# A change to a kernel

A Trainium2 kernel in Tile. Each change is traced through the code before it is run; then its result is given, and at the end why.

## The inputs

From the reference program:

~~~python
D_MODEL = 1024
BATCH = 1
SEQ = 256
DEPTH = 1
D_RNN = 1024
RNN_BLOCKS = 16
RNN_BW = D_RNN // RNN_BLOCKS
CONV_W = 4
LRU_C = 8.0
N_HEADS = 16
N_KV = 4
HEAD_DIM = 64
GROUP = N_HEADS // N_KV
WINDOW = 128
BLOCK_Q = 128
Q_DIM = N_HEADS * HEAD_DIM
KV_DIM = N_KV * HEAD_DIM
N_EXPERTS = 32
TOP_K = 4
D_FF = 1024
SWIGLU_LIMIT = 7.0
SWIGLU_ALPHA = 1.702
MOE_BLOCK = 128
EPS = 1e-6
SPLITS = (D_RNN, D_RNN, Q_DIM, KV_DIM, KV_DIM, D_MODEL, D_MODEL)
D_IN = sum(SPLITS)
kernel_name = "hybrid_rglru_swa_sink_moe_block"
_drawn_inputs = setup_inputs
def setup_inputs(seed: int = 0) -> dict:
    key = jax.random.key(seed)
    ks = jax.random.split(key, 24)
    f32 = jnp.float32
    L = DEPTH
    def nrm(k, shape, scale):
        return jax.random.normal(k, shape, f32) * scale
    def gain(k, shape):
        return 1.0 + 0.05 * jax.random.normal(k, shape, f32)
    u = jax.random.uniform(ks[12], (L, D_RNN), f32, 0.9, 0.999)
    sig = u ** (1.0 / LRU_C)
    rg_lambda = jnp.log(sig) - jnp.log1p(-sig)
    return {
        "x": nrm(ks[0], (BATCH, SEQ, D_MODEL), 1.0),
        "c": nrm(ks[1], (BATCH, D_MODEL), 1.0),
        "w_ada": nrm(ks[2], (L, D_MODEL, 6 * D_MODEL), 0.5 * D_MODEL ** -0.5),
        "b_ada": nrm(ks[3], (L, 6 * D_MODEL), 0.02),
        "norm_pre_mix": gain(ks[4], (L, D_MODEL)),
        "norm_post_mix": gain(ks[5], (L, D_MODEL)),
        "norm_pre_ffn": gain(ks[6], (L, D_MODEL)),
        "norm_post_ffn": gain(ks[7], (L, D_MODEL)),
        "w_in": nrm(ks[8], (L, D_MODEL, D_IN), D_MODEL ** -0.5),
        "b_in": nrm(ks[9], (L, D_IN), 0.02),
        "conv_w": nrm(ks[10], (L, CONV_W, D_RNN), CONV_W ** -0.5),
        "conv_b": nrm(ks[11], (L, D_RNN), 0.02),
        "rg_w_a": nrm(ks[13], (L, RNN_BLOCKS, RNN_BW, RNN_BW), RNN_BW ** -0.5),
        "rg_b_a": nrm(ks[14], (L, D_RNN), 0.02),
        "rg_w_x": nrm(ks[15], (L, RNN_BLOCKS, RNN_BW, RNN_BW), RNN_BW ** -0.5),
        "rg_b_x": nrm(ks[16], (L, D_RNN), 0.02),
        "rg_lambda": rg_lambda,
        "attn_sinks": nrm(ks[17], (L, N_HEADS), 0.5),
        "w_o_rnn": nrm(ks[18], (L, D_RNN, D_MODEL), D_RNN ** -0.5),
        "w_o_attn": nrm(ks[19], (L, Q_DIM, D_MODEL), Q_DIM ** -0.5),
        "w_out": nrm(ks[20], (L, D_MODEL, D_MODEL), D_MODEL ** -0.5),
        "router_w": nrm(ks[21], (L, D_MODEL, N_EXPERTS), D_MODEL ** -0.5),
        "router_b": nrm(ks[22], (L, N_EXPERTS), 0.01),
        "moe_w1": nrm(jax.random.fold_in(ks[23], 0), (L, N_EXPERTS, D_MODEL, 2 * D_FF), D_MODEL ** -0.5),
        "moe_b1": nrm(jax.random.fold_in(ks[23], 1), (L, N_EXPERTS, 2 * D_FF), 0.02),
        "moe_w2": nrm(jax.random.fold_in(ks[23], 2), (L, N_EXPERTS, D_FF, D_MODEL), D_FF ** -0.5),
        "moe_b2": nrm(jax.random.fold_in(ks[23], 3), (L, N_EXPERTS, D_MODEL), 0.02),
    }
def setup_inputs(seed=0):
    import zlib
    import numpy as np
    out = dict(_drawn_inputs(seed))
    spreads = {}
    factors = {'norm_post_ffn': 4.123,
     'rg_b_a': 8.0,
     'rg_b_x': 8.0,
     'attn_sinks': 4.331,
     'router_b': 3.359,
     'moe_b1': 8.0,
     'moe_b2': 8.0}
    for name, (base, spread) in spreads.items():
        noise = np.random.default_rng([zlib.crc32(name.encode()), seed]).standard_normal(out[name].shape)
        drawn = base * np.exp(spread * noise) if base else spread * noise
        out[name] = __import__('jax').numpy.asarray(drawn.astype(out[name].dtype))
    for name, factor in factors.items():
        out[name] = (out[name] * factor).astype(out[name].dtype)
    return out
~~~

## The kernel

This version passes the check below. Parts that the changes do not touch are left out, as marked.

~~~python
import math
from contextlib import ExitStack
import concourse.bass as bass
import concourse.tile as tile
from concourse import mybir
from concourse._compat import with_exitstack
F32 = mybir.dt.float32
F32R = mybir.dt.float32r
I32 = mybir.dt.int32
AF = mybir.ActivationFunctionType
OP = mybir.AluOpType
AX = mybir.AxisListType
ENG = mybir.EngineType
P = 128
D = 1024
S = 256
KC = D // P
NH = 16
E = 32
CAP = 64
ROUNDS = ((0, CAP), (64, 32), (96, 64), (160, 64), (224, 32))
EPS = 1e-6
LIMIT = 7.0
ALPHA = 1.702
RING = 16
AGAIN = 6
NEG = -1.0e30
ADA_WITH = {2: 2, 3: 2, 4: 1, 5: 1, 8: 1, 9: 1, 10: 1, 12: 1, 13: 1, 14: 1, 15: 1, 18: 1, 19: 1, 20: 1}
BIG = 3.0e38
VEC = {}
# ... lines 31 to 36 left out
NVEC = _o
ROWS = {"v": (0, 256), "sink": (256, 16), "rb": (272, 32)}
NROW = 304
@with_exitstack
def tile_hybrid_block(ctx: ExitStack, tc: tile.TileContext, x_in, c, vecs, rows, w_ada, w_g1, w_qk, w_v, w_gate,
                      w_bd, w_or, w_oa, w_o, w_router, w1, b1, w2, b2, out):
    nc = tc.nc
    consts = ctx.enter_context(tc.tile_pool(name="consts", bufs=1))
    big = ctx.enter_context(tc.tile_pool(name="big", bufs=1))
    ring = ctx.enter_context(tc.tile_pool(name="ring", bufs=RING))
    sm = ctx.enter_context(tc.tile_pool(name="sm", bufs=2))
    psum = ctx.enter_context(tc.tile_pool(name="psum", bufs=1, space=bass.MemoryType.PSUM))
    before_experts = ExitStack()
    tmp = before_experts.enter_context(tc.tile_pool(name="tmp", bufs=8))
    ctx.enter_context(tc.manual_schedule())
    def wtile(src, shape, queue=nc.sync):
        t = ring.tile([P] + list(shape), F32, name="w", tag="w")
        queue.dma_start(out=t, in_=src)
        return t
    def rtile(shape, name):
        return ring.tile([P] + list(shape), F32, name=name, tag="w")
    def t2(shape=(512,), parts=P, name="t2"):
        return tmp.tile([parts] + list(shape), F32, name=name, tag="t2")
    def bank(tag, shape=(512,), parts=P):
        return psum.tile([parts] + list(shape), F32, name="bank_" + tag, tag=tag, bufs={"p": 3, "a": 5}[tag])
    x = big.tile([P, 2, D], F32, name="x", tag="x")
# ... lines 63 to 67 left out
    wada = [ring.tile([P, 2, D], F32, name="w", tag="w")]
    for n in range(2):
        nc.sync.dma_start(out=wada[0][:, n], in_=w_ada[0, :, n])
    vec = consts.tile([P, NVEC], F32, name="vec")
    nc.scalar.dma_start(out=vec, in_=vecs)
    def v(name, j=None):
        o, w = VEC[name]
        return vec[:, o:o + w] if j is None else vec[:, o + j:o + j + 1]
    small = consts.tile([P, 8], F32, name="small")
# ... lines 77 to 84 left out
    lt = consts.tile([P, 4, 8], F32, name="lt")
# ... lines 86 to 90 left out
    ident = consts.tile([P, P], F32, name="ident")
    nc.vector.tensor_scalar(ident, diff, 0.0, None, op0=OP.is_equal)
    ada = consts.tile([P, 48], F32, name="ada")
    def ada_dot(wt, n, j):
        nc.vector.scalar_tensor_tensor(wt[:, n], wt[:, n], 1.0, sc_, op0=OP.mult, op1=OP.mult,
                                       accum_out=ada[:, j:j + 1])
    def rstd(ss, n):
        r = sm.tile([P, 2], F32, name="rs")
        nc.scalar.activation(r[:, :n], ss, AF.Sqrt, bias=eps, scale=1.0 / D)
        nc.vector.reciprocal(r[:, :n], r[:, :n])
        return r
# ... lines 102 to 112 left out
    scb = consts.tile([P, KC], F32, name="scb")
# ... lines 114 to 117 left out
    am = consts.tile([P, 2, KC], F32, name="am")
    xr = big.tile([P, KC, S + 3], F32, name="xr", tag="A")
    nc.vector.memset(xr[:, :, 0:3], 0.0)
    def split(w, pool=True):
        parts = []
        for h in range(2):
            t = ring.tile([P, 2, D], F32R, name="hl", tag="w")
            c_ = slice(h * D, (h + 1) * D)
            nc.scalar.activation(t[:, 0], w[:, c_], AF.Copy)
            (nc.gpsimd if h and pool else nc.vector).tensor_tensor(t[:, 1], w[:, c_], t[:, 0], op=OP.subtract)
            parts.append((t[:, 0], t[:, 1]))
        return parts
    def mm3(o, w, z, start, stop, **kw):
        nc.tensor.matmul(o, w[1], z[0], start=start, stop=False, **kw)
        nc.tensor.matmul(o, w[0], z[1], start=False, stop=False, **kw)
        nc.tensor.matmul(o, w[0], z[0], start=False, stop=stop, **kw)
    hTh = big.tile([P, KC, S], F32R, name="hTh", tag="h")
    hTl = ring.tile([P, KC, S], F32R, name="hTl", tag="w")
    def split_h(k):
        nc.scalar.activation(hTh[:, k], hT[k], AF.Copy)
        nc.vector.tensor_tensor(hTl[:, k], hT[k], hTh[:, k], op=OP.subtract)
    def lru_scales():
        z, q, p = lt[:, 0], lt[:, 1], lt[:, 2]
        nc.vector.tensor_scalar(q, z, 2.0, None, op0=OP.add)
        nc.vector.reciprocal(q, q)
        nc.vector.tensor_tensor(z, z, q, op=OP.mult)
        nc.vector.tensor_tensor(q, z, z, op=OP.mult)
        nc.vector.tensor_scalar(p, q, 1.0 / 17, None, op0=OP.mult)
        for n in (15, 13, 11, 9, 7, 5, 3):
            nc.vector.scalar_tensor_tensor(p, p, 1.0 / n, q, op0=OP.add, op1=OP.mult)
        nc.vector.scalar_tensor_tensor(p, p, 1.0, z, op0=OP.add, op1=OP.mult)
        nc.vector.tensor_scalar(q, v("lam"), -0.5, 0.0, op0=OP.mult, op1=OP.max)
        nc.vector.tensor_tensor(p, p, q, op=OP.add)
        nc.vector.tensor_scalar(lt[:, 3], p, -16.0, None, op0=OP.mult)
        nc.vector.tensor_scalar(z, p, 16.0, None, op0=OP.mult)
    g1b = [bank("p") for _ in range(3)] + [bank("a") for _ in range(5)]
    PLAIN = 1
    for k in range(KC):
        if k:
            wada.append(wtile(w_ada[k], (2, D)))
            ada_dot(wada[k], 0, k)
            ada_dot(wada[k], 1, 8 + k)
# ... lines 160 to 162 left out
        nc.vector.scalar_tensor_tensor(am[:, 0, k:k + 1], ada[:, 8 + k:9 + k], scb[:, k:k + 1], v("n_pre_mix", k),
                                       op0=OP.add, op1=OP.mult)
        nc.vector.tensor_tensor(am[:, 1, k:k + 1], ada[:, k:k + 1], vec[:, o_ + k:o_ + k + 1], op=OP.add)
        if k == 1:
            lru_scales()
        hT[k] = t2((S,), name="hT")
        nc.vector.tensor_scalar(hT[k], xnT[:, k], am[:, 0, k:k + 1], am[:, 1, k:k + 1], op0=OP.mult, op1=OP.add)
        if k >= PLAIN:
            whl = split(wt)
            split_h(k)
        for f in range(16):
            o = g1b[f // 2][:, (f % 2) * S:(f % 2 + 1) * S]
            fs = slice(f * P, (f + 1) * P)
            if k < PLAIN:
                nc.tensor.matmul(o, wt[:, fs], hT[k], start=k == 0 and f % 2 == 0, stop=False,
                                 skip_group_check=True)
            else:
                mm3(o, [t[:, f % 8 * P:(f % 8 + 1) * P] for t in whl[f // 8]], (hTh[:, k], hTl[:, k]), False, k == KC - 1, skip_group_check=True)
        if 4 <= k < 4 + PLAIN:
            split_h(k - 4)
    iota = consts.tile([P, S], F32, name="iota")
    nc.gpsimd.iota(iota, pattern=[[1, S]], base=0, channel_multiplier=0, allow_small_or_imprecise_dtypes=True)
    nd = t2((P + S,), name="nd")
    nd0, nd1 = nd[:, :P], nd[:, P:]
    nc.gpsimd.iota(nd0, pattern=[[1, P]], base=0, channel_multiplier=-1, allow_small_or_imprecise_dtypes=True)
    nc.gpsimd.affine_select(out=nd0, in_=nd0, pattern=[[-1, P]], compare_op=OP.is_ge, fill=NEG, base=0,
                            channel_multiplier=1)
    nc.gpsimd.iota(nd1, pattern=[[1, S]], base=-P, channel_multiplier=-1, allow_small_or_imprecise_dtypes=True)
    nc.gpsimd.affine_select(out=nd1, in_=nd1, pattern=[[-1, S]], compare_op=OP.is_ge, fill=NEG, base=P,
                            channel_multiplier=1)
    nc.gpsimd.affine_select(out=nd1, in_=nd1, pattern=[[1, S]], compare_op=OP.is_ge, fill=NEG, base=-1,
                            channel_multiplier=-1)
    gr = big.tile([P, KC, S], F32, name="gr", tag="gr")
    qT = big.tile([P, KC, S], F32, name="qT", tag="q")
    kT = big.tile([P, 2, S], F32, name="kT", tag="k")
    vv = big.tile([P, 2, S], F32, name="vv", tag="v")
    nc.vector.tensor_scalar(v("b_q"), v("b_q"), 0.125, None, op0=OP.mult)
    def mm_pair(w, z, mid, late=False):
        b = bank("p", (2, S))
        turns = [(n, k) for n in range(2) for k in range(KC)]
        if late:
            turns.sort(key=lambda nk: nk[1])
        for i, (n, k) in enumerate(turns):
            if i == KC:
                mid()
            mm3(b[:, n], [t[:, k * P:(k + 1) * P] for t in w[n]], [t[:, k] for t in z], k == 0 and (n == 0 or not late),
                k == KC - 1, skip_group_check=True)
        return b
    def mm_v(w, z, mid):
        mid()
        b = bank("p", (2, S))
        for t in range(2):
            for k in range(KC):
                mm3(b[:, t], [u[:, k, t * P:(t + 1) * P] for u in z],
                    [u[:, k % 4 * S:(k % 4 + 1) * S] for u in w[k // 4]], k == 0, k == KC - 1)
        return b
    def ev_k(b):
        for n in range(2):
            nc.scalar.activation(kT[:, n], b[:, n], AF.Identity, bias=v("b_k", n))
    def ev_q(i, b):
        for n in range(2):
            f = 2 * i + n
            nc.scalar.activation(qT[:, f], b[:, n], AF.Identity, bias=v("b_q", f), scale=0.125)
    def ev_v(b):
        nc.vector.tensor_tensor(vv, b, row[:, None, 0:256].to_broadcast([P, 2, S]), op=OP.add)
    mgate = {}
    def ev_gate(i, b):
        if i % 4 == 0:
            mgate[i // 4] = big.tile([P, KC, S], F32, name="mgate", tag="A" if i >= 4 else "sgr")
        for n in range(2):
            f = 2 * (i % 4) + n
            nc.scalar.activation(mgate[i // 4][:, f], b[:, n], AF.Sigmoid if i >= 4 else AF.Identity,
                                 bias=v("b_ga_r" if i >= 4 else "b_ga_a", f))
    late = {}
    def ada_run(j):
        for n in range(2):
            ada_dot(late[j], n, 2 * j + n)
    xcs, U = {}, {}
    def unit(u):
        if u not in U:
            t = rtile((4, 2, S), "rnn")
            U[u] = [t[:, i] for i in range(4)]
        return U[u]
    def conv_start(u):
        xc = xcs[u] = t2((2, S), name="xc")
        for n in range(2):
            f = 2 * u + n
            nc.scalar.activation(xc[:, n], xr[:, f, 0:S], AF.Identity, scale=v("cw0", f), bias=v("cb", f))
    def conv(u):
        xc = xcs[u]
        for n in range(2):
            f = 2 * u + n
            for w in range(1, 4):
                nc.vector.scalar_tensor_tensor(xc[:, n], xr[:, f, w:w + S], v(f"cw{w}", f), xc[:, n],
                                               op0=OP.mult, op1=OP.add)
    def rnn_mm(u):
        xc = xcs[u]
        ba, bx = bank("a", (2, S)), bank("a", (2, S))
        for n in range(2):
            f = 2 * u + n
            for i, b in enumerate((ba, bx)):
                for h in range(2):
                    hs = slice(h * 64, (h + 1) * 64)
                    nc.tensor.matmul(b[hs, n], wbd[hs, i, f], xc[hs, n], start=True, stop=True)
        return ba, bx
    def rnn_gates(u, bb):
        _, r_, i_, a_ = unit(u)
        for n in range(2):
            f = 2 * u + n
            nc.scalar.activation(r_[:, n], bb[0][:, n], AF.Sigmoid, bias=v("rba", f))
            nc.scalar.activation(i_[:, n], bb[1][:, n], AF.Sigmoid, bias=v("rbx", f))
        nc.gpsimd.tensor_tensor(i_, xcs[u], i_, op=OP.mult)
    def gelu(u):
        g = gr[:, 2 * u:2 * u + 2]
        z = unit(u)[0]
        nc.vector.tensor_tensor(z, g, g, op=OP.mult)
        nc.vector.tensor_scalar(z, z, 0.044715, 1.0, op0=OP.mult, op1=OP.add)
        nc.gpsimd.tensor_tensor(z, z, g, op=OP.mult)
    def gelu2(u):
        g, z = gr[:, 2 * u:2 * u + 2], unit(u)[0]
        nc.scalar.activation(z, z, AF.Sigmoid, scale=2.0 * math.sqrt(2.0 / math.pi))
        nc.gpsimd.tensor_tensor(g, z, g, op=OP.mult)
    def decay(u):
        y, r_, i_, a_ = U[u]
        for n in range(2):
            f = 2 * u + n
            nc.scalar.activation(a_[:, n], r_[:, n], AF.Exp, scale=lt[:, 3, f:f + 1])
            nc.scalar.activation(r_[:, n], r_[:, n], AF.Tanh, scale=lt[:, 0, f:f + 1])
    def decay2(u):
        y, r_, i_, a_ = U[u]
        z = t2((2, S))
        nc.vector.tensor_tensor(z, a_, a_, op=OP.mult)
        nc.vector.scalar_tensor_tensor(r_, z, 1.0, r_, op0=OP.add, op1=OP.mult)
    def mult_sqrt(u):
        nc.scalar.activation(U[u][1], U[u][1], AF.Sqrt)
    yr, ya = [], []
    def scan(u):
        y, r_, i_, a_ = U[u]
        nc.vector.memset(r_[:, :, 0:1], 1.0)
        nc.vector.tensor_tensor(i_, i_, r_, op=OP.mult)
        for n in range(2):
            nc.vector.tensor_tensor_scan(y[:, n], a_[:, n], i_[:, n], 0.0, op0=OP.mult, op1=OP.add)
        c_ = slice(2 * u, 2 * u + 2)
        nc.vector.tensor_tensor(y, gr[:, c_], y, op=OP.mult)
    def y_parts(u):
        y, c_ = U[u][0], slice(2 * u, 2 * u + 2)
        if not yr:
            yr.extend(ring.tile([P, KC, S], F32R, name="yr", tag="w") for _ in range(2))
        nc.scalar.activation(yr[0][:, c_], y, AF.Copy)
        nc.vector.tensor_tensor(yr[1][:, c_], y, yr[0][:, c_], op=OP.subtract)
    slopes = [2.0 ** (-8.0 * (h + 1) / NH) for h in range(NH)]
    STEPS = ((0, (0, 1, 2, 3)), (1, (0, 1)), (1, (2, 3)))
    hold, mxs, nms, ess, dens = {}, {}, {}, {}, {}
    def att_mm(pr, st):
        blk, gs = STEPS[st]
        n = P * (blk + 1)
        bb = [bank("a", (len(gs), n)) for _ in range(2)]
        for i, g in enumerate(gs):
            for half in range(2):
                hs = slice(half * 64, (half + 1) * 64)
                nc.tensor.matmul(bb[half][:, i], qT[hs, pr * 4 + g, blk * P:(blk + 1) * P], kT[hs, pr, 0:n],
                                 start=True, stop=True)
        return bb
    def att_tile(pr, half, blk, g0):
        return hold[pr, half][:, blk + g0 // 2].rearrange("p (g n) -> p g n", n=P * (blk + 1))
    def att_max(pr, st, bb):
        if st == 0:
            for half in range(2):
                hold[pr, half] = rtile((3, 512), "att")
            mxs[pr] = sm.tile([P, 2, 8], F32, name="mx")
        blk, gs = STEPS[st]
        n = P * (blk + 1)
        nd = nd0 if blk == 0 else nd1
        for half in range(2):
            t = att_tile(pr, half, blk, gs[0])
            for i, g in enumerate(gs):
                nc.vector.scalar_tensor_tensor(t[:, i], nd[:, :n], slopes[pr * 8 + half * 4 + g], bb[half][:, i],
                                               op0=OP.mult, op1=OP.add)
            nc.vector.tensor_reduce(mxs[pr][:, blk, half * 4 + gs[0]:half * 4 + gs[0] + len(gs)], t, axis=AX.X,
                                    op=OP.max)
        if st == 2:
            skp = row[:, None, 256 + 8 * pr:264 + 8 * pr].to_broadcast([P, 2, 8])
            nms[pr], ess[pr], dens[pr] = [sm.tile([P, 2, 8], F32, name=n_) for n_ in ("nm", "es", "den")]
            nc.vector.tensor_tensor(mxs[pr], mxs[pr], skp, op=OP.max)
            nc.vector.tensor_scalar(nms[pr], mxs[pr], -1.0, None, op0=OP.mult)
            nc.vector.tensor_tensor(ess[pr], nms[pr], skp, op=OP.add)
    def att_exp(pr, half):
        if half == 0:
            nc.scalar.activation(ess[pr], ess[pr], AF.Exp)
        for blk, gs in STEPS:
            t = att_tile(pr, half, blk, gs[0])
            for i, g in enumerate(gs):
                h = half * 4 + g
                nc.scalar.activation(t[:, i], t[:, i], AF.Exp, bias=nms[pr][:, blk, h:h + 1],
                                     accum_out=dens[pr][:, blk, h:h + 1])
    def att_norm(pr, half):
        den = dens[pr][:, :, half * 4:half * 4 + 4]
        nc.vector.tensor_tensor(den, den, ess[pr][:, :, half * 4:half * 4 + 4], op=OP.add)
        nc.vector.reciprocal(den, den)
        for blk, gs in STEPS:
            t = att_tile(pr, half, blk, gs[0])
            nc.gpsimd.tensor_tensor(t, t, den[:, blk, gs[0]:gs[0] + len(gs), None].to_broadcast(list(t.shape)),
                                    op=OP.mult)
    pTs = {}
    def att_turn(pr, blk, kbs):
        for kb in kbs:
            for half in range(2):
                b = bank("a", (4, P))
                for g in range(4):
                    t = att_tile(pr, half, blk, 0 if blk == 0 else g // 2 * 2)
                    gi = g if blk == 0 else g % 2
                    nc.tensor.transpose(b[:, g], t[:, gi, kb * P:(kb + 1) * P], ident)
                pT = pTs[kb, half] = t2((4, P))
                if half == 0:
                    nc.scalar.activation(pT, b, AF.Copy)
                else:
                    nc.vector.tensor_copy(pT, b)
    def att_apply(pr, blk):
# ... lines 381 to 386 left out
        if not ya:
            ya.append(big.tile([P, KC, S], F32R, name="ya", tag="q"))
            ya.append(ring.tile([P, KC, S], F32R, name="ya", tag="w"))
        hi, lo = [t[:, pr * 4:pr * 4 + 4, blk * P:(blk + 1) * P] for t in ya]
        nc.scalar.activation(hi, o, AF.Copy)
        nc.vector.tensor_tensor(lo, o, hi, op=OP.subtract)
    W = [w_qk[i] for i in range(5)] + [w_v] + [w_gate[i] for i in range(8)]
    W += [w_oa[i] for i in range(4)] + [w_or[i] for i in range(4)] + [w_o[i] for i in range(4)]
    NW = len(W)
    w_in_, whl = {}, {}
    loads, rest = [], [*range(8, 12), *range(16, 20), *range(12, 16), *range(20, 24)]
    for i in range(NW):
        loads.append(("w", i))
        for _ in range(ADA_WITH.get(i - 1, 0)):
            loads.append(("a", rest.pop(0)))
    assert not rest
    def load_until(i):
        while loads and (i is None or ("w", i) in loads or loads[0][0] == "a"):
            kind, m = loads.pop(0)
            if kind == "a":
                late[m] = wtile(w_ada[m], (2, D))
            else:
                w_in_[m] = wtile(W[m], (2048,))
    late_work = []
    def AHEAD(i):
        return 2 if i < 12 else 3 if i < 15 else 4
    def step(i, ev, mid=lambda: None):
        if i + 1 < NW:
            whl[i + 1] = split(w_in_[i + 1], i < 24)
        for f in late_work:
            f()
        load_until(min(i + AHEAD(i), NW - 1))
        z = (hTh, hTl) if i < 14 else ya if i < 18 else yr
        if i >= 22:
            late_work.clear()
            return
        b = mm_v(whl.pop(i), z, mid) if i == 5 else mm_pair(whl.pop(i), z, mid, i in (14, 18))
        late_work[:] = [lambda: ev(b)]
    nxt_ada = [m for _, m in loads if _ == "a"]
    def adas(n=1):
        for _ in range(n):
            ada_run(nxt_ada.pop(0))
    load_until(1)
    row = consts.tile([P, NROW], F32, name="row")
    nc.sync.dma_start(out=cb, in_=w_bd)
    nc.sync.dma_start(out=row, in_=bass.AP(tensor=rows.tensor, offset=rows.offset, ap=[[0, P], [1, NROW]]))
    rw = consts.tile([P, KC, E], F32, name="rw")
# ... lines 434 to 440 left out
    for f in range(8):
        b_ = g1b[4 + f // 2][:, (f % 2) * S:(f % 2 + 1) * S]
        nc.vector.tensor_scalar(gr[:, f], b_, v("b_gr", f), None, op0=OP.add)
    conv_start(0)
    conv_start(1)
# ... lines 446 to 449 left out
    bb = rnn_mm(0)
# ... lines 451 to 454 left out
    bb = rnn_mm(1)
    s0 = []
    step(3, lambda b: ev_q(2, b), lambda: s0.append(att_mm(0, 0)))
    rnn_gates(1, bb)
    gelu2(0)
# ... lines 460 to 475 left out
    s1 = []
    step(6, lambda b: ev_gate(0, b), lambda: s1.append(att_mm(1, 1)))
    att_norm(0, 0)
    att_exp(0, 1)
# ... lines 480 to 498 left out
    bb = rnn_mm(2)
# ... lines 500 to 514 left out
    bb = rnn_mm(3)
# ... lines 516 to 525 left out
    mg = big.tile([P, KC, S], F32, name="mg", tag="h")
    mgp = []
    def merge_a(i, b):
        c_ = slice(2 * i, 2 * i + 2)
        nc.vector.tensor_tensor(mg[:, c_], mgate[0][:, c_], b, op=OP.mult)
    def merge_r(i, b):
        if not mgp:
            mgp.extend(big.tile([P, KC, S], F32R, name="mgp", tag=tag) for tag in ("sgr", "gr"))
        c_ = slice(2 * i, 2 * i + 2)
        t = t2((2, S))
        nc.vector.tensor_tensor(t, mgate[1][:, c_], b, op=OP.mult)
        nc.vector.tensor_tensor(mg[:, c_], mg[:, c_], t, op=OP.add)
        nc.scalar.activation(mgp[0][:, c_], mg[:, c_], AF.Copy)
        nc.vector.tensor_tensor(mgp[1][:, c_], mg[:, c_], mgp[0][:, c_], op=OP.subtract)
    step(14, lambda b: merge_a(0, b))
# ... lines 541 to 561 left out
    step(21, lambda b: merge_r(3, b))
    nc.vector.tensor_tensor(ada[:, 16:48], ada[:, 16:48], vec[:, o_ + 16:o_ + 48], op=OP.add)
    gm, a2, gf, sh2 = ada[:, 16:24], ada[:, 32:40], ada[:, 40:48], ada[:, 24:32]
    nc.vector.tensor_tensor(gm, gm, v("n_post_mix"), op=OP.mult)
    nc.vector.scalar_tensor_tensor(a2, a2, 1.0, v("n_pre_ffn"), op0=OP.add, op1=OP.mult)
    nc.vector.tensor_tensor(gf, gf, v("n_post_ffn"), op=OP.mult)
    def spread(dst, col):
        for i in range(2):
            b = bank("p")
            for n in range(4):
                k = 4 * i + n
                nc.tensor.transpose(b[:, n * P:(n + 1) * P], col[:, k:k + 1].to_broadcast([P, P]), ident)
            nc.scalar.activation(dst(i), b, AF.Copy)
    rws = big.tile([P, 2, D], F32, name="rws", tag="h")
    b2s = [big.tile([E, 512], F32, name="b2s", tag=tag) for tag in ("k", "v")]
    for i in range(2):
        nc.scalar.dma_start(out=b2s[i], in_=b2[:, i * 512:(i + 1) * 512])
    b1s = consts.tile([P, 512], F32, name="b1s")
    nc.scalar.dma_start(out=b1s, in_=b1)
    counts_ = t2((2, P), name="before")
    before, ones = counts_[:, 0], counts_[:, 1]
    nc.gpsimd.iota(before, pattern=[[1, P]], base=0, channel_multiplier=-1, allow_small_or_imprecise_dtypes=True)
    nc.vector.tensor_scalar(before, before, 0.0, None, op0=OP.is_gt)
    nc.vector.memset(ones, 1.0)
    ht = big.tile([P, 2, D], F32, name="ht", tag="q")
    h2T = big.tile([P, 2, KC, P], F32, name="h2T", tag="A")
    lg = consts.tile([P, 2, E + 4], F32, name="lg")
    nc.gpsimd.memset(lg[:, :, E:], -BIG)
    top = consts.tile([P, 2, 8], F32, name="top")
    mk = consts.tile([P, 2, E + 4], F32, name="mk")
    gate = consts.tile([P, 2, E], F32, name="gate")
    gslot = consts.tile([P, 3], F32, name="gslot")
    mask = consts.tile([P, 2, E], F32, name="mask")
    pos = consts.tile([P, 2, E], F32, name="pos")
    sums = consts.tile([P, 2, 4], F32, name="sums")
    cnt = consts.tile([1, E], I32, name="cnt")
    mixb = {(t, h): bank("a") for t in range(2) for h in range(2)}
    def halves(h):
        return slice(h * 512, (h + 1) * 512)
    def w_out(t, ks):
        for k in ks:
            w = whl[22 + k // 2][k % 2]
            for h in range(2):
                mm3(mixb[t, h], [m_[:, k, t * P:(t + 1) * P] for m_ in mgp], [w_[:, halves(h)] for w_ in w], k == 0,
                    k == KC - 1)
    def square(src, t, i):
        j = t2()
        nc.scalar.activation(j, src, AF.Square, accum_out=sums[:, t, i:i + 1])
    def first_half(t, i):
        part = sm.tile([P, 1], F32, name="part")
        nc.vector.tensor_scalar(part, sums[:, t, i:i + 1], 1.0 / D, EPS, op0=OP.mult, op1=OP.add)
        return part
    def rstd2(t, i, part=None):
        part = first_half(t, i) if part is None else part
        r = sm.tile([P, 1], F32, name="rs2")
        nc.scalar.activation(r, sums[:, t, i + 1:i + 2], AF.Sqrt, bias=part, scale=1.0 / D)
        nc.vector.reciprocal(r, r)
        return r
    def residual(t, mid=lambda: None):
        m = [t2() for _ in range(2)]
        for h in range(2):
            square(mixb[t, h], t, h)
            nc.vector.tensor_tensor(m[h], mixb[t, h], rws[:, 0, halves(h)], op=OP.mult)
        mid()
        r = rstd2(t, 0)
        for h in range(2):
            s = halves(h)
            nc.vector.scalar_tensor_tensor(x[:, t, s], m[h], r, x[:, t, s], op0=OP.mult, op1=OP.add)
            square(x[:, t, s], t, 2 + h)
            (nc.gpsimd if h else nc.vector).tensor_tensor(ht[:, t, s], x[:, t, s], rws[:, 1, s], op=OP.mult)
    def norm2(t, mid=lambda: None):
        part = first_half(t, 2)
        mid()
        r = rstd2(t, 2, part)
        nc.vector.tensor_scalar(ht[:, t, halves(0)], ht[:, t, halves(0)], r, None, op0=OP.mult)
        nc.scalar.activation(ht[:, t, halves(1)], ht[:, t, halves(1)], AF.Copy, scale=r)
    def turn_h2(t):
        for h in range(2):
            b = bank("p", (4, P))
            for n in range(4):
                nc.tensor.transpose(b[:, n], ht[:, t, (4 * h + n) * P:(4 * h + n + 1) * P], ident)
            if h == 0:
                nc.vector.tensor_copy(h2T[:, t, 0:4], b)
            else:
                nc.scalar.activation(h2T[:, t, 4:8], b, AF.Copy)
    def shifts():
        b = bank("p", (E,))
        for k in range(KC):
            nc.tensor.matmul(b, sh2[:, k:k + 1].to_broadcast([P, P]), rw[:, k], start=k == 0, stop=k == KC - 1)
        nc.vector.tensor_tensor(row[:, 272:304], row[:, 272:304], b, op=OP.add)
    def logits(t):
        lb = bank("p", (E,))
        for k in range(KC):
            nc.tensor.matmul(lb, h2T[:, t, k], rw[:, k], start=k == 0, stop=k == KC - 1)
        return lb
    def choose(t, lb):
        nc.vector.tensor_tensor(lg[:, t, :E], lb, row[:, 272:304], op=OP.add)
        nc.vector.max(out=top[:, t], in_=lg[:, t, :E])
        nc.vector.tensor_scalar(nv[:, t:t + 1], top[:, t, 0:1], -1.0, None, op0=OP.mult)
        nc.vector.memset(top[:, t, 4:8], -BIG)
        nc.vector.match_replace(out=mk[:, t], in_to_replace=top[:, t], in_values=lg[:, t], imm_value=BIG)
        nc.vector.tensor_scalar(mask[:, t], mk[:, t, :E], 1.0e38, None, op0=OP.is_ge)
    def number(t):
        pb = bank("p", (E,))
        nc.tensor.matmul(pb, before, mask[:, t], start=True, stop=t == 0)
        if t:
            nc.tensor.matmul(pb, ones, mask[:, 0], start=False, stop=True)
        nc.vector.scalar_tensor_tensor(pos[:, t], pb, 1.0, mask[:, t], op0=OP.add, op1=OP.mult)
        nc.vector.tensor_scalar(pos[:, t], pos[:, t], -1.0, None, op0=OP.add)
    def weigh():
        for t in range(2):
            nc.scalar.activation(gate[:, t], lg[:, t, :E], AF.Exp, bias=nv[:, t:t + 1])
        for t in range(2):
            nc.vector.scalar_tensor_tensor(gate[:, t], gate[:, t], 1.0, mask[:, t], op0=OP.mult, op1=OP.mult,
                                           accum_out=den_g[:, t:t + 1])
        nc.vector.reciprocal(den_g, den_g)
        for t in range(2):
            nc.vector.tensor_scalar(gate[:, t], gate[:, t], den_g[:, t:t + 1], None, op0=OP.mult)
    xgs = {}
    def slots(b, t, out):
        nc.vector.tensor_tensor(out, iota[:, None, 0:CAP].to_broadcast([P, 4, CAP]),
                                pos[:, t, 4 * b:4 * b + 4, None].to_broadcast([P, 4, CAP]), op=OP.is_equal)
    def gather(b, i, ts=range(2), ps=None):
        if b not in xgs:
# ... lines 686 to 688 left out
            xgs[b] = (big.tile([P, KC, 4, CAP], F32, name="xg", tag="A" if b % 2 else "gr"), pms)
# ... lines 690 to 692 left out
        for n in range(2):
            f = 2 * i + n
            for t in ts:
                nc.tensor.matmul(ps[:, n], ht[:, t, f * P:(f + 1) * P], pms[:, t].rearrange("p a b -> p (a b)"),
                                 start=t == 0 and n == 0 if len(ts) == 1 else t == 0, stop=t == 1,
                                 skip_group_check=len(ts) == 1)
        if ts[-1] == 1:
# ... lines 700 to 703 left out
    for i in range(22, 26):
# ... lines 705 to 708 left out
        if i == 22:
            shifts()
            spread(lambda i: rws[:, 0, halves(i)], gm)
        if i == 23:
            spread(lambda i: rws[:, 1, halves(i)], a2)
            nc.scalar.activation(warm, eps, AF.Sqrt)
    order = [(E // 2 + i) % E for i in range(E)]
# ... lines 716 to 741 left out
    most = consts.tile([1, 1], I32, name="most")
    nc.vector.tensor_reduce(most, cnt[:, at_end[0]:at_end[-1] + 1], axis=AX.X, op=OP.max)
    xgs[b0] = (big.tile([P, KC, 4, CAP], F32, name="xg", tag="A" if b0 % 2 else "gr"), pm0)
    before_experts.close()
    tmp2 = ctx.enter_context(tc.tile_pool(name="tmp2", bufs=1))
    def t3(tag, shape=(512,)):
        return tmp2.tile([P] + list(shape), F32, name=tag, tag=tag, bufs=1)
    def shape(r):
        s0, w = ROUNDS[r]
        return s0, w, P // w, D // (P // w)
    def gather1(e, r):
        s0, w, q_, n_ = shape(r)
        pms = t3("s", (2, w))
        for t in range(2):
            nc.vector.tensor_scalar(pms[:, t], iota[:, s0:s0 + w], pos[:, t, e:e + 1], None, op0=OP.is_equal)
        ps = bank("p", (n_,))
        for t in range(2):
            for q in range(q_):
                nc.tensor.matmul(ps[q * w:(q + 1) * w], pms[:, t], ht[:, t, q * n_:(q + 1) * n_], start=t == 0, stop=t == 1)
        xs = t3("ys", (n_,))
        nc.scalar.activation(xs, ps, AF.Copy)
        j_ = n_ // P
        xg = t3("aT", (j_, q_, w))
        nc.vector.tensor_tensor(xg, turned(xs).rearrange("p j (q s) -> p j q s", q=q_),
                                sh2.rearrange("p (q j) -> p j q", q=q_)[:, :, :, None].to_broadcast([P, j_, q_, w]),
                                op=OP.add)
        return xg
    def first(e, xk, w1t, ks=range(KC), bb=None, r=0):
        _, w, q_, n_ = shape(r)
        bb = bb or (bank("a"), bank("a"))
        for k in ks:
            if k == KC - 1:
                for i, o in enumerate(bb):
                    for q in range(q_):
                        c0 = 4 * e + 2 * i + q * n_ // 512
                        nc.tensor.matmul(o[q * w:(q + 1) * w, :n_], ident[:, c0:c0 + 1].to_broadcast([P, w]),
                                         b1s[:, q * n_ % 512:q * n_ % 512 + n_], start=False, stop=False)
            for i, o in enumerate(bb):
                for q in range(q_):
                    c0 = i * D + q * n_
                    nc.tensor.matmul(o[q * w:(q + 1) * w, :n_], xk(k), w1t[k][:, c0:c0 + n_], start=k == 0,
                                     stop=k == KC - 1)
        return bb
    def swiglu(bb, r=0):
        n_ = shape(r)[3]
        g, l = [b[:, :n_] for b in bb]
        gl, s, li = t3("gl", (n_,)), t3("s", (n_,)), t3("ys" if r else "li", (n_,))
        nc.vector.tensor_scalar(gl, g, LIMIT, None, op0=OP.min)
        nc.scalar.activation(s, gl, AF.Sigmoid, scale=ALPHA)
        nc.vector.tensor_scalar(li, l, LIMIT, -LIMIT, op0=OP.min, op1=OP.max)
        nc.vector.scalar_tensor_tensor(li, li, 1.0, gl, op0=OP.add, op1=OP.mult)
        nc.vector.tensor_tensor(li, li, s, op=OP.mult)
        return li
    def turned(li):
        n = li.shape[-1] // P
        ps = bank("p", (n, P))
        for j in range(n):
            nc.tensor.transpose(ps[:, j], li[:, j * P:(j + 1) * P], ident)
        return ps
    def turn(li, aT):
        nc.scalar.activation(aT, turned(li), AF.Copy)
    def marks(e, r):
        s0, w, q_, _ = shape(r)
        pg = t3("pg1" if r else "pg", (2, q_, w))
        for t in range(2):
            nc.vector.tensor_scalar(pg[:, t], iota[:, None, s0:s0 + w].to_broadcast([P, q_, w]), pos[:, t, e:e + 1], None,
                                    op0=OP.is_equal)
        return pg
    def spots(e, pg, r=0, tag=None):
        ps = bank("p", (S + 1,))
        for t in range(2):
            nc.tensor.transpose(ps[:, t * P:(t + 1) * P], pg[:, t].rearrange("p a b -> p (a b)"), ident)
        for t in range(2):
            nc.tensor.matmul(ps[:, S:], pg[:, t].rearrange("p a b -> p (a b)"), gate[:, t, e:e + 1], start=t == 0,
                             stop=t == 1)
        i = 2 if tag else int(r > 0)
        G = tmp2.tile([P, S], F32R, name="G", tag=tag or ("G", "G1")[i], bufs=1)
        g = gslot[:, i:i + 1]
        nc.scalar.activation(G, ps[:, :S], AF.Copy)
        nc.scalar.activation(g, ps[:, S:], AF.Copy)
        return G, g
    def second(aT, w2t, G, ks=range(KC), y=None, r=0):
        _, w, q_, n_ = shape(r)
        y = y or bank("a")
        j_ = n_ // P
        for k in ks:
            lhs = aT[:, k % j_, k // j_ * w:(k // j_ + 1) * w]
            for q in range(q_):
                nc.tensor.matmul(y[q * w:(q + 1) * w, :n_], lhs, w2t[k // 2][:, k % 2, q * n_:(q + 1) * n_],
                                 start=k == 0, stop=k == KC - 1)
        if ks[-1] < KC - 1:
            return y
        hi, lo = [tmp2.tile([P, n_], F32R, name="ys", tag=tag, bufs=1) for tag in ("ys", "gl")]
        nc.scalar.activation(hi, y[:, :n_], AF.Copy, scale=G[1])
        nc.vector.scalar_tensor_tensor(lo, y[:, :n_], G[1], hi, op0=OP.mult, op1=OP.subtract)
        return hi, lo
    def combine(G, ys, r=0):
        _, w, q_, n_ = shape(r)
        for t in range(2):
            for q in range(q_):
                b, qs = bank("p", (n_,)), slice(q * w, (q + 1) * w)
                for i in (1, 0):
                    nc.tensor.matmul(b, G[0][qs, t * P:(t + 1) * P], ys[i][qs], start=i == 1, stop=i == 0)
                d = ff[:, t, q * n_:(q + 1) * n_]
                nc.vector.tensor_tensor(d, d, b, op=OP.add)
    def gates_turned():
        ps = bank("p", (S,), E)
        for t in range(2):
            nc.tensor.transpose(ps[:, t * P:(t + 1) * P], gate[:, t], ident)
        gT = t3("pm", (S,))
        nc.vector.tensor_copy(gT[:E], ps)
        return gT
    def bias2(gT):
        for t in range(2):
            for h in range(2):
                b = bank("p")
                nc.tensor.matmul(b, gT[:E, t * P:(t + 1) * P], b2s[h], start=True, stop=True)
                nc.scalar.activation(ff[:, t, halves(h)], b, AF.Copy)
    engines = [ENG.PE, ENG.Activation, ENG.DVE]
    def more(n, r, body):
        with tc.If(n > ROUNDS[r][0]):
            body(r)
            if r + 1 < len(ROUNDS):
                more(n, r + 1, body)
    def w1_load(e, spaces=()):
        ts = []
        for k in range(KC):
            if k < KC - len(spaces):
                ts.append(wtile(w1[e, k], (2 * D,)))
            else:
                t = big.tile([P, 2 * D], F32, name="w", tag=spaces[k - KC])
                nc.sync.dma_start(out=t, in_=w1[e, k])
                ts.append(t)
        return ts
    def w2_load(e):
        return [wtile(w2[e, k], (2, D)) for k in range(4)]
    def first_more(e, r, w1t):
        if r == 1:
            spare[:] = [bank("a"), bank("a")]
        x1 = gather1(e, r)
        first(e, lambda k: x1[:, k % x1.shape[1], k // x1.shape[1]], w1t, bb=spare, r=r)
        turn(swiglu(spare, r), held[e % 2, r])
    def second_more(e, r, w2t):
        G = spots(e, marks(e, r), r)
        combine(G, second(held[e % 2, r], w2t, G, r=r), r)
    held, act, num, w1ts, w2ts, spare = {}, {}, {}, {}, {}, []
    e = order[0]
    w1ts[e] = w1_load(e)
    bb = None
    xk = lambda e: lambda k: xgs[e // 4][0][:, k, e % 4]
    gather(b0, 0, (1,), pss[0])
    gather(b0, 1, (1,), pss[1])
    bb = first(e, xk(e), w1ts[e], range(0, 2))
    gather(b0, 2, (1,), pss[2])
    bb = first(e, xk(e), w1ts[e], range(2, 4), bb)
    gather(b0, 3, (1,), pss[3])
    bb = first(e, xk(e), w1ts[e], range(4, 8), bb)
    weigh()
    act[e] = swiglu(bb)
    def note(e):
        num[e] = nc.values_load(cnt[:, e:e + 1], engines=engines, min_val=0, max_val=S,
                                skip_runtime_bounds_check_because="a count of the tokens")
    for n in range(1, E - 1):
        p_, e = order[n - 1], order[n]
        if n == 1:
            gT = gates_turned()
        pg = marks(p_, 0)
        w1ts[e] = w1_load(e, ("sgr", "h", "A") if n == 1 else ())
        bb = first(e, xk(e), w1ts[e])
        if n >= AGAIN:
            note(e)
            more(num[e], 1, lambda r: first_more(e, r, w1ts[e]))
        w2ts[p_] = w2_load(p_)
        aT = t3("aT", (4, P))
        turn(act[p_], aT)
        G = spots(p_, pg)
        act[e] = swiglu(bb)
        if n == 1:
            ff = big.tile([P, 2, D], F32, name="ff", tag="h")
            bias2(gT)
            halls = [big.tile([P, 4, P], F32, name="held", tag=tag) for tag in "kv"]
            hall = big.tile([P, 4, 4, P], F32, name="held", tag="sgr")
            halls += [hall[:, i] for i in range(4)]
            for i in range(2):
                held.update({(i, 2): halls[i], (i, 3): halls[2 + i], (i, 1): halls[4 + i][:, 0:2],
                             (i, 4): halls[4 + i][:, 2:4]})
        if n > AGAIN:
            more(num[p_], 1, lambda r: second_more(p_, r, w2ts[p_]))
        ys = second(aT, w2ts[p_], G)
        if n < E - 4:
            for i in (0, 1) if n == 1 else (n % 4,):
                gather(order[n - n % 4 + 4] // 4, i)
        combine(G, ys)
    p_, e = order[-2:]
    w1ts[e], w2ts[p_], w2ts[e] = w1_load(e), w2_load(p_), w2_load(e)
    pg = marks(p_, 0)
    aT = t3("pm", (4, P))
    turn(act[p_], aT)
    G = spots(p_, pg)
    pg = marks(e, 0)
    bb = first(e, xk(e), w1ts[e])
    act[e] = swiglu(bb)
    every = engines + [ENG.SP]
    some = nc.values_load(most, engines=every, min_val=0, max_val=S,
                          skip_runtime_bounds_check_because="a count of the tokens")
    with tc.If(some > CAP):
        note(e)
        more(num[e], 1, lambda r: first_more(e, r, w1ts[e]))
        flat = w1ts[e]
        wt = [w.rearrange("p (a b) -> p a b", a=2) for w in flat[:4]]
        for f in order[:AGAIN]:
            again = nc.values_load(cnt[:, f:f + 1], engines=every, min_val=0, max_val=S,
                                   skip_runtime_bounds_check_because="a count of the tokens")
            with tc.If(again > CAP):
                for k in range(KC):
                    nc.scalar.dma_start(out=flat[k], in_=w1[f, k])
                first_more(f, 1, flat)
                more(again, 2, lambda r: first_more(f, r, flat))
                for k in range(4):
                    nc.scalar.dma_start(out=wt[k], in_=w2[f, k])
                second_more(f, 1, wt)
                more(again, 2, lambda r: second_more(f, r, wt))
        more(num[p_], 1, lambda r: second_more(p_, r, w2ts[p_]))
        more(num[e], 1, lambda r: second_more(e, r, w2ts[e]))
    nc.scalar.activation(warm, eps, AF.Sqrt)
    y = second(aT, w2ts[p_], G, range(0, 2), bank("p"))
    aT_e = t3("aT", (4, P))
    turn(act[e], aT_e)
    G_e = spots(e, pg, tag="li")
    gfr = rtile((2, 512), "gfr")
    spread(lambda i: gfr[:, i], gf)
    y = second(aT, w2ts[p_], G, range(2, 4), y)
    fb = {(t, h): bank("a") for t in range(2) for h in range(2)}
    for (t, h), b in fb.items():
        nc.tensor.matmul(b, ident, ff[:, t, halves(h)], start=True, stop=False, skip_group_check=True)
    def combine_last(G, ys, stop):
        for i in range(2):
            for (t, h), b in fb.items():
                qs = slice(h * CAP, (h + 1) * CAP)
                nc.tensor.matmul(b, G[0][qs, t * P:(t + 1) * P], ys[i][qs], start=False, stop=stop and i == 1,
                                 skip_group_check=True)
    ys = second(aT, w2ts[p_], G, range(4, 8), y)
    y = second(aT_e, w2ts[e], G_e, range(0, 2), bank("p"))
    combine_last(G, ys, False)
    combine_last(G_e, second(aT_e, w2ts[e], G_e, range(2, 8), y), True)
    os, junk = [rtile((2, 2, 512), n_) for n_ in ("os", "junk")]
    def out_square(t, h):
        nc.scalar.activation(junk[:, t, h], fb[t, h], AF.Square, accum_out=sums[:, t, h:h + 1])
    def out_gain(t, h):
        nc.vector.tensor_tensor(os[:, t, h], fb[t, h], gfr[:, h], op=OP.mult)
    def out_add(t, h, r):
        o = os[:, t, h]
        nc.vector.scalar_tensor_tensor(o, o, r, x[:, t, halves(h)], op0=OP.mult, op1=OP.add)
        (nc.scalar if t and h else nc.sync).dma_start(out=out[t * P:(t + 1) * P, halves(h)], in_=o)
    out_square(0, 0)
    out_gain(0, 0)
    out_square(0, 1)
    out_gain(0, 1)
    part = first_half(0, 0)
    out_square(1, 0)
    out_gain(1, 0)
    r0 = rstd2(0, 0, part)
    out_square(1, 1)
    out_add(0, 0, r0)
    out_add(0, 1, r0)
    out_gain(1, 1)
    r1_ = rstd2(1, 0)
    out_add(1, 0, r1_)
    out_add(1, 1, r1_)
def kernel(**inputs):
    import numpy as np
    import concourse.bacc as bacc
    from concourse.bass_utils import run_bass_kernel_spmd
    a = {k: np.asarray(z)[0] if k != "c" else np.asarray(z) for k, z in inputs.items()}
    def cols(z):
        return z.reshape(-1, P).T
    heads = []
    for pr in range(2):
        for g in range(4):
            heads += [8 * pr + g, 8 * pr + 4 + g]
    perm = np.concatenate([np.arange(h * 64, h * 64 + 64) for h in heads])
    w_in, b_in = a["w_in"], a["b_in"]
    cut = np.cumsum([0, D, D, D, 256, 256, D, D])
    wi = [w_in[:, cut[i]:cut[i + 1]] for i in range(7)]
    bi = [b_in[cut[i]:cut[i + 1]] for i in range(7)]
    wi[2], bi[2] = wi[2][:, perm], bi[2][perm]
    def pairs(w):
        n = w.shape[1] // 256
        return w.reshape(KC, P, n, 2, P).transpose(2, 1, 3, 0, 4)
    ada_order = [j for k in range(8) for j in (k, 8 + k)] + list(range(16, 48))
    w_ada = a["w_ada"].T.reshape(48, P, D)[ada_order].reshape(24, 2, P, D).transpose(0, 2, 1, 3)
    vecs = np.concatenate([cols(z) for z in (
        a["b_ada"], a["norm_pre_mix"], a["norm_post_mix"], a["norm_pre_ffn"], a["norm_post_ffn"],
        bi[0], bi[1], bi[2], bi[3], bi[5], bi[6], a["conv_w"][0], a["conv_w"][1], a["conv_w"][2], a["conv_w"][3],
        a["conv_b"], a["rg_b_a"], a["rg_b_x"], a["rg_lambda"])], axis=1)
    rows = np.concatenate([bi[4], a["attn_sinks"], a["router_b"]])[None]
    bd = np.stack([a[n].reshape(KC, 2, 64, 64).transpose(1, 2, 0, 3).reshape(P, KC, 64)
                   for n in ("rg_w_a", "rg_w_x")], axis=1).reshape(P, D)
    apart = lambda z: np.concatenate([z[..., 0::2], z[..., 1::2]], axis=-1)
    arrays = {
        "x": a["x"].reshape(2, P, D).transpose(1, 0, 2),
        "c": a["c"],
        "vecs": vecs,
        "rows": rows,
        "w_ada": w_ada,
        "w_g1": np.concatenate([wi[0], wi[1]], axis=1).reshape(KC, P, 2048),
        "w_qk": np.concatenate([pairs(wi[3]), pairs(wi[2])], axis=0),
        "w_v": wi[4].reshape(KC, P, S).transpose(1, 0, 2),
        "w_gate": np.concatenate([pairs(wi[6]), pairs(wi[5])], axis=0),
        "w_bd": bd,
# ... lines 1052 to 1060 left out
    arrays = {f"in_{k}_dram": np.ascontiguousarray(z) for k, z in arrays.items()}
    nc = bacc.Bacc("TRN2", target_bir_lowering=False, num_devices=1)
    args = [nc.dram_tensor(k, z.shape, F32, kind="ExternalInput").ap() for k, z in arrays.items()]
    args.append(nc.dram_tensor("out_0_dram", (S, D), F32, kind="ExternalOutput").ap())
# ... lines 1065 to 1069 left out
~~~

## The check

Each version is built for the chip and then run in the instruction-level simulator with its race detector on. The run must end, and the outputs must be finite and agree with the reference within bounds. A version can fail by a data race, a semaphore race, a deadlock, NaN or inf, wrong values, a read of memory that it has not written, or a refusal by the build. The simulator fills memory that was never written with NaN and refuses most reads of bytes that still belong to an earlier tile. Tile gives a tile its slot at its first write; tiles of one tag take their slots in the order in which the code first writes them, while other ready work may be reordered; a deadlock over slots is found when the kernel is built. The race detector takes semaphore waits and drains, with what follows from them, as order. Queue order serves between TensorE's matmuls and transposes, except in the row-tile case below; on another engine it does not order a compute instruction's write after an earlier compute instruction's read, whatever the distance. It also counts as data races, when nothing orders them, two engines on one PSUM bank and 32-partition quadrant, reads included; two matmuls from different row tiles of one tiling mode into one bank and quadrant; and two Pool instructions in which different Q7 cores both read or both write the same 16 partitions, the cores being counted from each operand's start partition. A wait on an engine's compute instruction covers its earlier compute instructions. Most reads of SBUF or PSUM bytes last written under another tensor's name are refused, padding included.

## Change 1, to the kernel above

~~~diff
--- before.py
+++ after.py
@@ -940,7 +940,6 @@
     G = spots(p_, pg)
     pg = marks(e, 0)
     bb = first(e, xk(e), w1ts[e])
-    act[e] = swiglu(bb)
     every = engines + [ENG.SP]
     some = nc.values_load(most, engines=every, min_val=0, max_val=S,
                           skip_runtime_bounds_check_because="a count of the tokens")
@@ -963,6 +962,7 @@
                 more(again, 2, lambda r: second_more(f, r, wt))
         more(num[p_], 1, lambda r: second_more(p_, r, w2ts[p_]))
         more(num[e], 1, lambda r: second_more(e, r, w2ts[e]))
+    act[e] = swiglu(bb)
     nc.scalar.activation(warm, eps, AF.Sqrt)
     y = second(aT, w2ts[p_], G, range(0, 2), bank("p"))
     aT_e = t3("aT", (4, P))
@@ -989,9 +989,13 @@
         nc.scalar.activation(junk[:, t, h], fb[t, h], AF.Square, accum_out=sums[:, t, h:h + 1])
     def out_gain(t, h):
         nc.vector.tensor_tensor(os[:, t, h], fb[t, h], gfr[:, h], op=OP.mult)
-    def out_add(t, h, r):
+    def out_add(t, h, r, vector=True):
         o = os[:, t, h]
-        nc.vector.scalar_tensor_tensor(o, o, r, x[:, t, halves(h)], op0=OP.mult, op1=OP.add)
+        if vector:
+            nc.vector.scalar_tensor_tensor(o, o, r, x[:, t, halves(h)], op0=OP.mult, op1=OP.add)
+        else:
+            nc.scalar.activation(o, o, AF.Copy, scale=r)
+            nc.gpsimd.tensor_tensor(o, o, x[:, t, halves(h)], op=OP.add)
         (nc.scalar if t and h else nc.sync).dma_start(out=out[t * P:(t + 1) * P, halves(h)], in_=o)
     out_square(0, 0)
     out_gain(0, 0)
@@ -1003,7 +1007,7 @@
     r0 = rstd2(0, 0, part)
     out_square(1, 1)
     out_add(0, 0, r0)
-    out_add(0, 1, r0)
+    out_add(0, 1, r0, False)
     out_gain(1, 1)
     r1_ = rstd2(1, 0)
     out_add(1, 0, r1_)
~~~

### Trace

1. The diff, hunk by hunk.
- Hunk 1 removes `act[e] = swiglu(bb)` from before `tc.If(some > CAP)`. It touches the two "a" banks of `bb` and the `tmp2` tags "gl", "s", "li".
- Hunk 2 puts the call after the If. The two banks are now written before the block and read after it.
- Hunk 3 gives `out_add` a path with a ScalarE Copy, `scale=r`, and a GpSimd add on `os[:, t, h]` and `x`.
- Hunk 4 uses that path for `os[:, 0, 1]` with `r0`.

2. Slots of tag "a". `bank` gives `bufs={"p": 3, "a": 5}`, which is all 8 banks. `first` takes `bb = bb or (bank("a"), bank("a"))`, written by matmuls before the If. The only readers are in `swiglu`: `tensor_scalar(gl, g, LIMIT, ...)` and `tensor_scalar(li, l, ...)`. Before the change both banks could be released ahead of the If, so the block had 5 slots. Now 2 are held across the whole block and 3 remain. Is another "a" tile held across it? The `y` of the last loop trip is read into `hi, lo` before the If, and the `fb` banks are first written after it. The count stays at 3.

3. Demand inside the block, in code order.
- `first_more(e, 1)`: `spare[:] = [bank("a"), bank("a")]`, pair S0, 2 slots, total 4. Rounds 2 to 4 in the nested Ifs of `more` reuse `spare`, so the last access of S0 lies in the innermost If.
- First trip, f = 16: inside `tc.If(again > CAP)`, `first_more(f, 1, flat)` takes pair S1. It needs S0 released, whose accesses all lie in an earlier sibling If. Then `second_more(f, 1)` calls `second`, where `y = y or bank("a")` takes one more slot.
- Nested `second_more` rounds 2, 3, 4 each take a `y`.
- Trips f = 18 and f = 21 repeat this. The last two `more` calls take only `y` tiles.

4. Does it fit in 3? If release follows the last access, the peak is a pair plus one `y`, which with `bb` makes 2+2+1 = 5 and fits exactly. That holds even when S1 is kept while one `y` lives. If a tile is kept until the end of the If in which it was made, the trip holds S1 and the round-1 `y`, and the nested round-2 `y` needs a sixth slot.

5. The main loop gives a test of this. For n ≥ 6, `bb` is written, then `more(num[e], 1, first_more)` runs, then `swiglu(bb)`: 2 held plus the pair makes 4. So holding banks across an If builds. For the stricter case, take the old code with release at the end of the making block. One trip would hold S1, y1, y2, y3, y4, which is 6 > 5 at the innermost round, since each `y` is made in a still-open enclosing If. That would not have built, so a tile made in a block is freed before the nested If that follows it, at least when last read at the level where it was made. The `y` tiles therefore take one slot at a time. S1 is last read in a nested If; even if its release lags, the total is 5. S0 is made inside its own If, which closes before S1 is written.

6. SBUF tags, `bufs=1`. "gl", "s" and "ys" are used inside the If by `swiglu(spare, r)`, `gather1` and `second`. The moved `swiglu` now makes its tiles afterwards, in code order. "gl" is last read by `combine`; it is next taken by the moved `swiglu`, and by `second(..., range(4, 8), y)` only after `swiglu` has read it. "li" is no longer held across the If. It is read by `turn(act[e], aT_e)`, then taken by `spots(e, pg, tag="li")`, as before. No cycle forms.

7. Does the block overwrite what the moved call reads? It reloads `flat[k]`, which is `w1ts[e]`, but `swiglu` reads only `bb`; the weights were consumed by the matmuls of `first` before the If. Banks of live tiles are not shared, so no `start=True` inside lands in `bb`. After the If, `fb` needs 4 "a" slots; `bb` is released by `swiglu`, which does not depend on `fb`.

8. Hunks 3 and 4. `os` comes from `ring` and `x` from `big`, both SBUF, so GpSimd touches no PSUM. A Copy with a pointer scale already appears in `norm2` and `second`, and the Trainium skill ("ScalarE: Activation LUTs") allows a per-partition scale and lists copy in every table set. The chain `out_gain(0, 1)`, Copy, add, DMA is on one tile slice and is tracked by Tile. The value is o·r + x, with one more rounding at most. `r0` has tag "rs2" with 2 slots and `r1_` takes the second. The Pool add starts at partition 0 on all operands, so each core stays on its own 16 partitions, and no other Pool instruction is near.

9. Weighing. No certain fault was found. The riskiest point is the "a" tag: 2 slots held across nested Ifs, with a worst-case peak of 5 of 5. The line `bufs={"p": 3, "a": 5}` covers it with no margin, given step 5. A later release than argued would show as a slot deadlock at build. The forecast is a pass, with deadlock as the alternative.

Verdict before the run: it passes the check (chance of passing: 66 in 100).

### Result

The version deadlocked.

~~~text
DeadlockException: Deadlock detected!
Tile bank_a_22067 (needed by I-22060, BassTileConditionalBlock from kernel.py::946) is waiting for a slot of tag 'a' of pool 'psum' (bufs=5); only 2 of that tag's slots are held (by bank_a_22016, bank_a_22017), but this control-flow block can't start until as many are free as its body uses.
If the tiles on a line above must be live at the same time, raise bufs= for their tag or give some of them another tag.
  line 1069, in kernel: with tile.TileContext(nc) as tc:
~~~

## Trying a fix

The waiting block, line 946, is `tc.If(some > CAP)`. The two holders, `bank_a_22016` and `bank_a_22017`, are the `bb` pair: hunk 2 puts its only reader, `act[e] = swiglu(bb)`, after the block, so the pair cannot be released first. Of 5 "a" slots 3 are free, and the block can't start until its whole demand is free. The refusal puts that demand above 3; the old version built with 5, so it is 4 or 5. Step 5 underestimated it. The body asks for fresh pairs in `first_more` and a fresh `y` in each `second_more`. The repair must bound the body's demand to 3 without moving `swiglu` back. Sharing one pair throughout the body, with its first bank as `y`, needs 2 whatever the release rule.

~~~diff
--- before.py
+++ after.py
@@ -877,5 +877,5 @@
         return [wtile(w2[e, k], (2, D)) for k in range(4)]
     def first_more(e, r, w1t):
-        if r == 1:
+        if r == 1 and not shared:
             spare[:] = [bank("a"), bank("a")]
         x1 = gather1(e, r)
@@ -884,6 +884,6 @@
     def second_more(e, r, w2t):
         G = spots(e, marks(e, r), r)
-        combine(G, second(held[e % 2, r], w2t, G, r=r), r)
-    held, act, num, w1ts, w2ts, spare = {}, {}, {}, {}, {}, []
+        combine(G, second(held[e % 2, r], w2t, G, y=shared[0] if shared else None, r=r), r)
+    held, act, num, w1ts, w2ts, spare, shared = {}, {}, {}, {}, {}, [], []
     e = order[0]
     w1ts[e] = w1_load(e)
@@ -945,4 +945,5 @@
                           skip_runtime_bounds_check_because="a count of the tokens")
     with tc.If(some > CAP):
+        shared[:] = spare[:] = [bank("a"), bank("a")]
         note(e)
         more(num[e], 1, lambda r: first_more(e, r, w1ts[e]))
~~~

The body now names two "a" tiles, so with `bb` the total is 4 of 5. Each use of `shared[0]` as `y` follows the `swiglu` that read it, and Tile orders the reuse. The new risk is a PSUM tile first written in one nested If and used in its siblings; the `held` tiles already live that way in SBUF. Another tag's shortage behind this one is possible, but their demand inside the block is unchanged. A pass is likely. Chance of passing: 82 in 100.

The patched version passed the check.

The run confirms that two shared "a" tiles fit beside `bb`, with `swiglu(bb)` still after the If; it was not run on a chip. It does not settle whether the old demand was 4 or 5, nor prove hunks 3 and 4 alone. The patch cures the fault. It gives up bank rotation inside the block: each trip's pair and each `y` wait for earlier uses. No other printed block needs mending.

## Why change 1 failed

The deciding rule is in the message: a control-flow block "can't start until as many are free as its body uses". Slots of tiles that the body does not use, and that are freed only after the block, cannot count towards that need, however the tiles take turns inside. Before the change `swiglu(bb)` stood ahead of the If and freed both banks, so all five could serve the body.

On a chip. The build stops while the instructions are being ordered, so no program exists and nothing reaches a chip.

The trace in hindsight. Step 2 counted the 3 free slots correctly. Steps 4 and 5 went wrong. "The peak is a pair plus one `y`" took the block's need to be a hand count of the tiles live together, and assumed slots are granted one tile at a time inside it.

Step 5's "So holding banks across an If builds" rests on the `first_more` block of the main loop, which makes only two "a" tiles in all. The `second_more` block there makes four but follows `swiglu(bb)`. The block of the moved call makes 46 in the failing version: 2 for `e`, 36 for the six experts of `order[:AGAIN]`, and 8 in the last two `more` calls. Step 3 names only three of the six trips. The patched version makes 2.

The sum 6 > 5 excluded only release at the end of the making block. "The total is 5" did not follow, since a need of 4 or 5 also fitted the old build. For the same reason the sum did not show that "The `y` tiles therefore take one slot at a time". Step 9 named the right tag, then passed a zero-margin fit that had no precedent.

To carry over. When a change leaves a pooled tile held across a `tc.If`, compare the slots of that tag left free with what the whole body uses, nested blocks included. The fit is shown when the body makes no more tiles of the tag than are free; a hand count of the live peak does not show it.
